# Hybrid transformer layer: windowed attention, gated linear attention and output projection

A Trainium2 kernel in Tile, and a series of changes to it. Each change is traced through the code, then its result is given.

The kernel walks the sequence in super-blocks of 1024 rows, each in two groups `g` of 512. `ln_T` transposes the normalised input, applies gain and bias and splits it into `hT_hi` and `hT_lo`, and `gemm` forms each product from three matmuls per `k` on split operands, with weights loaded, split and released through `pool_r` and `pool_w`. `gla_phase` runs `gates` and `unit` beside the next projections, `attn_phase` does the windowed attention, and `out_phase` adds the residual, the gated embedding and the last normalisation. The code is issued through `tick`, `defer` and side generators, while data waits between TensorE, VectorE, ScalarE, GPSIMD and the DMA queues follow the tiles that are written and read. Tiles share the slots of their tag, such as the 61 of tag `u`, and in `head` the order on VectorE, ScalarE and GPSIMD is the order of the code.

## The inputs

The reference program's inputs, by name, type and shape:

~~~text
x: float32 [1, 2048, 1024]
p: float32 [1, 1, 2048, 256]
ln_in_g: float32 [1024]
ln_in_b: float32 [1024]
w_in: float32 [1, 1024, 3600]
w_gla_gate: float32 [1, 16, 256]
b_gla_gate: float32 [1, 256]
rel_bias: float32 [1, 8, 257]
gla_norm_g: float32 [1, 4, 128]
w_out: float32 [1, 1024, 1024]
w_ple: float32 [1, 256, 1024]
w_ple_gate: float32 [1, 1024, 1024]
b_ple_gate: float32 [1, 1024]
ln_g: float32 [1, 1024]
ln_b: float32 [1, 1024]
~~~

## The kernel

This version passes the check below. Parts that the changes do not touch are left out, as marked.

~~~python
import heapq
from contextlib import ExitStack
import numpy as np
import concourse.bacc as bacc
import concourse.bass as bass
import concourse.tile as tile
from concourse import mybir
from concourse._compat import with_exitstack
from concourse.bass_utils import run_bass_kernel_spmd
import concourse._compat as _compat
def _quiet(msg, *args, **kwargs):
    kwargs.pop("level", None)
_compat.warn_once_per_call_stack = _quiet
_compat.log.warn_once_per_call_stack = _quiet
try:
    bass.log.warn_once_per_call_stack = _quiet
except Exception:
    pass
F32 = mybir.dt.float32
F32R = mybir.dt.float32r
I32 = mybir.dt.int32
AF = mybir.ActivationFunctionType
OP = mybir.AluOpType
AX = mybir.AxisListType
NEG = -1e30
ALPHA = 2.0 ** 0.25
NU = 61
DELAY = 1
LN_EPS = 1e-5
RMS_EPS = 1e-6
TAU_INV = 1.0 / 16.0
QSCALE = 0.125
@with_exitstack
def hymba_layer_kernel(
    ctx: ExitStack,
    tc: tile.TileContext,
    x: bass.AP,
    p: bass.AP,
    wi: bass.AP,
# ... lines 40 to 48 left out
):
    nc = tc.nc
    seq = x.shape[0]
    NSB = seq // 1024
    base = ctx.enter_context(tc.tile_pool(name="base", bufs=1))
    pool_w = ctx.enter_context(tc.tile_pool(name="pool_w", bufs=8))
    pool_r = ctx.enter_context(tc.tile_pool(name="pool_r", bufs=2))
    pool_u = ctx.enter_context(tc.tile_pool(name="pool_u", bufs=NU))
    pool_p = ctx.enter_context(tc.tile_pool(name="pool_p", bufs=5))
    pool_t = ctx.enter_context(tc.tile_pool(name="pool_t", bufs=4))
    small = ctx.enter_context(tc.tile_pool(name="small", bufs=4))
    dram = ctx.enter_context(tc.tile_pool(name="dram", bufs=1, space=bass.MemoryType.DRAM))
    pproj = ctx.enter_context(tc.tile_pool(name="pproj", bufs=2, space=bass.MemoryType.PSUM))
    ptp = ctx.enter_context(tc.tile_pool(name="ptp", bufs=1, space=bass.MemoryType.PSUM))
    def U(name, dt=F32):
        return pool_u.tile([128, 512], dt, name=name, tag="u")
    clock = {"t": 0, "n": 0}
    pend = []
    lazy = []
    sides = []
    def defer(n, fn, heap=pend):
        clock["n"] += 1
        heapq.heappush(heap, (clock["t"] + n, clock["n"], fn))
    def run_pend(limit, heap=pend):
        while heap and heap[0][0] <= limit:
            heapq.heappop(heap)[2]()
    def step(sd):
        try:
            w = next(sd["gen"])
            sd["due"] += (1 if w is None else w) * sd["scale"]
            sd["done"] += 1
            if sd["done"] == sd["limit"]:
                sd["over"] = True
        except StopIteration:
            sd["over"] = True
    def tick():
        clock["t"] += 1
        run_pend(clock["t"])
        run_pend(clock["t"], lazy)
        for sd in list(sides):
            while not sd["over"] and sd["due"] <= clock["t"]:
                step(sd)
    def set_side(gen, scale=1.0, delay=0.0, limit=None, carry=False):
        sides.append({"gen": gen, "scale": scale, "due": clock["t"] + 1 + delay, "done": 0,
                      "limit": limit, "over": False, "carry": carry})
    def end_sides(every=False):
        for sd in list(sides):
            while not sd["over"] and (every or not sd["carry"]):
                step(sd)
        sides[:] = [sd for sd in sides if not sd["over"]]
    def end_pend():
        run_pend(1 << 60)
# ... lines 101 to 103 left out
    ident = base.tile([128, 128], F32, name="ident")
    anti = base.tile([128, 128], F32, name="anti")
# ... lines 106 to 110 left out
    vecs = base.tile([128, 30], F32, name="vecs")
# ... lines 112 to 114 left out
    hbpg = base.tile([128, 8], F32, name="hbpg")
    nc.vector.tensor_scalar(hbpg, vecs[:, 16:24], 0.5, None, op0=OP.mult)
    nhalf = base.tile([128, 8], F32, name="nhalf")
    nc.vector.memset(nhalf, -0.5)
    state = [[base.tile([128, 128], F32, name=f"st{s}_{i}") for i in range(2)] for s in range(2)]
    for s in range(2):
        nc.vector.memset(state[s][0], 0.0)
    wgt = base.tile([128, 256], F32R, name="wgt")
    def copy_split(src, hi, lo, lo_eng):
        nc.vector.tensor_copy(hi, src)
        lo_eng.tensor_tensor(lo, src, hi.bitcast(F32), op=OP.subtract)
    def rstd_of(var, eps, n):
        v1 = small.tile([128, 4], F32, name="v1")
        nc.vector.tensor_scalar(v1[:, :n], var, eps, None, op0=OP.add)
        r = small.tile([128, 4], F32, name="rstd")
        nc.gpsimd.tensor_tensor(r[:, :n], v1[:, :n], nhalf[:, :n], op=OP.pow)
        return r
    def x_load(sb, g, blocks=range(4)):
        xs = []
        for b in blocks:
            t0 = sb * 1024 + g * 512 + b * 128
            xs.append([U("x"), U("x")])
            for hf in range(2):
                nc.sync.dma_start(xs[-1][hf], x[t0:t0 + 128, hf * 512:(hf + 1) * 512])
        return xs
    def pair_stat(sts):
        mv = small.tile([128, 2, 2], F32, name="bmv2")
        for b, st in enumerate(sts):
            nc.vector.bn_aggr(mv[:, b, :], st)
        return mv, rstd_of(mv[:, :len(sts), 1], LN_EPS, len(sts))
    def pair_nm(mv, r, n=2):
        nm = small.tile([128, 2], F32, name="nmr2")
        nc.vector.scalar_tensor_tensor(nm[:, :n], mv[:, :n, 0], -1.0, r[:, :n], op0=OP.mult, op1=OP.mult)
        return nm
    def x_stat(xs, blocks):
        sts = []
        for b in blocks:
            st = small.tile([128, 2, 6], F32, name="bst")
            for i, h in enumerate(xs[b]):
                nc.vector.bn_stats(st[:, i, :], h)
            sts.append(st)
            yield
        mr = pair_stat(sts)
        yield
        nm = pair_nm(*mr, len(sts))
        yield mr[1], nm
    def x_half(t, r, nm, b, eng):
        if eng is nc.scalar:
            nc.scalar.activation(t, t, AF.Identity, bias=nm[:, b:b + 1], scale=r[:, b:b + 1])
        else:
            eng.tensor_scalar(t, t, r[:, b:b + 1], nm[:, b:b + 1], op0=OP.mult, op1=OP.add)
    def x_norm(xs, on_act=False):
        for b in range(4):
            st = small.tile([128, 2, 6], F32, name="bst")
            for i, h in enumerate(xs[b]):
                nc.vector.bn_stats(st[:, i, :], h)
            mv = small.tile([128, 2], F32, name="bmv")
# ... lines 172 to 174 left out
            if on_act:
                nm = small.tile([128, 1], F32, name="nmr")
                nc.vector.scalar_tensor_tensor(nm, mv[:, 0:1], -1.0, r[:, 0:1], op0=OP.mult, op1=OP.mult)
            for t in xs[b]:
                if on_act:
                    nc.scalar.activation(t, t, AF.Identity, bias=nm, scale=r[:, 0:1])
                else:
                    nc.vector.tensor_scalar(t, t, mv[:, 0:1], r[:, 0:1], op0=OP.subtract, op1=OP.mult)
            yield
    def ln_T(g, xs, pst, blocks=range(4)):
        c0 = blocks[0] * 128
        c = slice(c0, c0 + 128 * len(blocks))
        for k in range(8):
            ps = pst()
            for b in blocks:
                nc.tensor.transpose(ps[:, b * 128:(b + 1) * 128],
                                    xs[b][k // 4][:, (k % 4) * 128:(k % 4 + 1) * 128], ident)
            t = U("t")
            nc.scalar.activation(t[:, c], ps[:, c], AF.Identity, bias=lnb[:, k:k + 1], scale=lng[:, k:k + 1])
            if c0 == 0:
                hT_hi[k][g] = U("hh", F32R)
                hT_lo[k][g] = U("hl", F32R)
            copy_split(t[:, c], hT_hi[k][g][:, c], hT_lo[k][g][:, c],
                       nc.vector if k % 2 or len(blocks) < 4 else nc.gpsimd)
            yield
    order = []
    keys = []
    wt = {}
    queued = []
    kept = {}
    def w_cols(i):
        return order[i].shape[1] * order[i].shape[2]
    def w_tile(pool, dt, i, name, tag="w"):
        return pool.tile([128, 1088], dt, name=name, tag=tag)[:, 0:w_cols(i)].rearrange(
            "p (k c) -> p k c", c=order[i].shape[2])
    def w_flat(t):
        return t.rearrange("p k c -> p (k c)").bitcast(F32)
    def first_use(i):
        return keys.index(keys[i]) == i
    def w_load(i, pool=pool_r, tag="r"):
        if i >= len(order) or i in wt or not first_use(i):
            return
        wt[i] = w_tile(pool, F32, i, "wraw", tag)
        queued.append(nc.sync.dma_start(wt[i], order[i]).ins)
    def w_fetch(i):
        wt[i] = w_tile(pool_w, F32R, i, "whi"), w_tile(pool_w, F32R, i, "wlo")
        for n in range(2):
            nc.sync.dma_start(w_flat(wt[i][n]), kept[keys[i]][n])
    def w_keep(i):
        if keys.count(keys[i]) > 1:
            kept[keys[i]] = d = dram.tile([2, 128, w_cols(i)], F32, name="wkept%d" % i)
            for n in range(2):
                nc.sync.dma_start(d[n], w_flat(wt[i][n]))
    def w_split(i, part=None):
        if i < len(order) and i not in wt and not first_use(i):
            w_fetch(i)
        if i not in wt or isinstance(wt[i], tuple) and len(wt[i]) == 2:
            return
        if part != "lo":
            raw = wt[i]
            hi = w_tile(pool_w, F32R, i, "whi")
            if part == "act":
                nc.scalar.activation(hi, raw, AF.Copy)
            else:
                nc.vector.tensor_copy(hi, raw)
            wt[i] = (raw, hi, None)
        if part in (None, "lo"):
            raw, hi, _ = wt[i]
            lo = w_tile(pool_w, F32R, i, "wlo")
            nc.gpsimd.tensor_tensor(lo, raw, hi.bitcast(F32), op=OP.subtract)
            wt[i] = (hi, lo)
            w_keep(i)
    def w_next(i):
        w_split(i)
        w_load(i + 2)
    def w_done(i):
        del wt[i]
        defer(DELAY, lambda: w_next(i + 4), lazy)
    def gemm(i, ks, c0, rhs, evac, last, cols=slice(0, 512), ps=None, lo_last=False):
        w_split(i)
        hi, lo = wt[i]
        if ps is None:
            ps = pproj.tile([128, 512], F32, name="proj")
        n = 3 * ks
        j = 0
        job = [[(k, hi, 0), (k, hi, 1), (k, lo, 0)] for k in range(ks)]
        if lo_last:
            job = [j[:2] for j in job] + [j[2:] for j in job]
# ... lines 263 to 270 left out
        if evac:
            defer(1, lambda: evac(ps))
    def h_rhs(g):
        return lambda k: (hT_hi[k][g], hT_lo[k][g])
    AQ, AK, AV, AG, GQ, GK, GV, GG = 0, 4, 8, 12, 16, 18, 20, 24
# ... lines 276 to 278 left out
    I = lambda *ns: [("i", n) for n in ns]
# ... lines 280 to 291 left out
    def take(n):
        c = cur[0]
        cur[0] += n
        return list(range(c, c + n))
    def load_rows():
        rows = []
        for i in range(2):
            for hf in range(2):
                t = pool_p.tile([128, 640], F32, name="rows", tag="p")
                nc.sync.dma_start(t[:, 0:512], bass.AP(
                    tensor=lnrow.tensor, offset=lnrow.offset + i * 1024 + hf * 512,
                    ap=[[0, 128], [1, 512]]))
                rows.append(t[:, 0:512])
        return rows
    def ln_store(sb, g, b, hf, y, rows, eng, mul=None):
        (mul or nc.vector).tensor_tensor(y, y, rows[hf], op=OP.mult)
        eng.tensor_tensor(y, y, rows[2 + hf], op=OP.add)
        ln_put(sb, g, b, hf, y)
    def ln_put(sb, g, b, hf, y):
        t0 = sb * 1024 + g * 512 + b * 128
        nc.sync.dma_start(out[t0:t0 + 128, hf * 512:(hf + 1) * 512], y)
    def ln_out(sb, g, rows, ys, pst):
        for b in range(4):
            st = small.tile([128, 2, 6], F32, name="bst")
# ... lines 316 to 324 left out
            mv = small.tile([128, 2], F32, name="bmv")
            nc.vector.bn_aggr(mv, st)
            nm = small.tile([128, 1], F32, name="nmu")
            nc.vector.tensor_scalar(nm, mv[:, 0:1], -1.0, None, op0=OP.mult)
            y = [U("ysb"), U("ysb")]
            for hf in range(2):
                nc.scalar.activation(y[hf], pss[hf], AF.Identity, bias=nm)
            r = rstd_of(mv[:, 1:2], LN_EPS, 1)
            yield
            yield
            for hf in range(2):
                nc.vector.scalar_tensor_tensor(y[hf], y[hf], r[:, 0:1], rows[hf],
                                               op0=OP.mult, op1=OP.mult)
                nc.gpsimd.tensor_tensor(y[hf], y[hf], rows[2 + hf], op=OP.add)
                ln_put(sb, g, b, hf, y[hf])
            yield
    def ln_last(sb, g, rows, ys, pst):
        st = [small.tile([128, 8, 6], F32, name="bst8") for _ in range(4)]
        y = [[U("ysb"), U("ysb")] for _ in range(4)]
        pss = {}
        def part(b, ks, ps):
            c = lambda k: slice(k % 4 * 128, k % 4 * 128 + 128)
            for k in ks:
                nc.tensor.transpose(ps[:, c(k)], ys[k][:, b * 128:(b + 1) * 128], ident)
            for k in ks:
                nc.vector.bn_stats(st[b][:, k, :], ps[:, c(k)])
        sc = {}
        def scale(b0):
            mv, r = pair_stat(st[b0:b0 + 2])
            nm = pair_nm(mv, r)
            for b in range(2):
                sc[b0 + b] = mv[:, b, 0:1], r[:, b:b + 1], nm[:, b:b + 1]
        def norm(b, hf):
            src = pss[b] if hf else y[b][0]
            nc.scalar.activation(y[b][hf], src, AF.Identity, bias=sc[b][2], scale=sc[b][1])
        def fin(b, hf, eng, mul=None):
            norm(b, hf)
            ln_store(sb, g, b, hf, y[b][hf], rows, eng, mul)
        for b in range(4):
            ps = pst(0)
            part(b, range(4), ps)
            nc.scalar.activation(y[b][0], ps, AF.Copy)
            yield 3
        yield 2
        for b in range(2):
            pss[b] = pst(0)
            part(b, range(4, 6), pss[b])
            yield 1
        yield 9
        for b in range(2):
            part(b, range(6, 8), pss[b])
            yield 1.5
        scale(0)
        yield 3
        fin(0, 1, nc.gpsimd)
        fin(0, 0, nc.gpsimd)
        yield 1
        for b in range(2, 4):
            pss[b] = pst(b - 2)
            part(b, range(4, 6), pss[b])
        fin(1, 0, nc.gpsimd, nc.gpsimd)
        yield 3.5
        norm(1, 1)
        yield 100
        TT = lambda eng, b, hf, i, op: eng.tensor_tensor(y[b][hf], y[b][hf], rows[2 * i + hf], op=op)
        for b in range(2, 4):
            part(b, [6], pss[b])
        TT(nc.vector, 1, 1, 0, OP.mult)
        for b in range(2, 4):
# ... lines 394 to 413 left out
    def silu_evac(ps, k, g, first):
        t = U("t")
        nc.scalar.activation(t, ps, AF.Tanh, scale=0.5)
        if first:
            mix[k][g] = U("mix")
            nc.vector.scalar_tensor_tensor(mix[k][g], t, 1.0, ps, op0=OP.add, op1=OP.mult)
        else:
            nc.vector.scalar_tensor_tensor(t, t, 1.0, ps, op0=OP.add, op1=OP.mult)
            nc.vector.scalar_tensor_tensor(mix[k][g], t, 0.5, mix[k][g], op0=OP.mult, op1=OP.mult)
    Fd = dram.tile([8, 64, 768], F32, name="relrows")
    khist = dram.tile([4, 2, 128, 512], F32, name="khist")
    vhist = dram.tile([2, 4, 2, 2, 128, 512], F32, name="vhist")
    def rel_load():
        ext = pool_t.tile([128, 6, 256], F32, name="ext", tag="t").rearrange("p a b -> p (a b)")[0:8, 0:768]
        nc.sync.dma_start(ext[:, 511:767], relr[:, 0:256])
        return ext
    def rel_rows(ext):
        nc.vector.memset(ext[:, 767:768], 0.0)
        nc.vector.tensor_copy(ext[:, 0:511], ext[:, 511:512].to_broadcast([8, 511]))
        nc.scalar.dma_start(Fd, ext[:, None, :].to_broadcast([8, 64, 768]))
    def gla_phase(sb):
        es = ExitStack()
        gps = es.enter_context(tc.tile_pool(name="glaps", bufs=1, space=bass.MemoryType.PSUM))
# ... lines 437 to 440 left out
        ps_tp = lambda: ptp.tile([128, 512], F32, name="tp")
        ps_kv = lambda: gps.tile([128, 512], F32, name="kvp")
        ins = {}
        def ev_q(u):
            def ev(ps):
                ins[u, "q"] = U("gq")
                nc.scalar.activation(ins[u, "q"], ps, AF.Copy, scale=QSCALE)
            return ev
        def ev_k(u):
            def ev(ps):
                ins[u, "k"] = U("gk")
                nc.scalar.activation(ins[u, "k"], ps, AF.Copy)
            return ev
        def gemm_v(i, u, b0, lo_last=False, last=False):
# ... lines 455 to 458 left out
            W = [wt[i + n] if nw > 256 else [t.rearrange("p (k a) c -> p k (a c)", a=2) for t in wt[i + n]]
# ... lines 460 to 465 left out
            for b in (b0, b0 + 1):
                if nw > 256 or b == b0:
                    ps = pproj.tile([128, 512], F32, name="proj")
# ... lines 469 to 487 left out
        def ev_vg(ps, u, b):
            v, gl = ins[u, "v"][b // 2][:, b % 2, :], ins[u, "g"]
            nc.scalar.activation(v, ps[:, 0:256], AF.Copy)
            nc.scalar.activation(gl[:, b * 16:b * 16 + 16], ps[:, 256:272], AF.Copy)
            if b == 3:
                defer(3, lambda: ev_g(u % 2, gl))
        def ev_g(g, gl):
            p2 = ps_tp()
            for b in range(4):
                nc.tensor.transpose(p2[0:16, b * 128:(b + 1) * 128], gl[:, b * 16:b * 16 + 16], ident)
            hl = glrT[g]
            nc.scalar.activation(hl[0:16, :], p2[0:16, :], AF.Copy)
            nc.scalar.activation(hl[64:80, :], p2[0:16, :], AF.Copy)
            nc.vector.tensor_tensor(hl[32:48, :], p2[0:16, :], hl[0:16, :].bitcast(F32), op=OP.subtract)
        half = [slice(0, 64), slice(64, 128)]
        gated = {}
        def gates(s, g):
            eL, en, L, kd = (U(n) for n in ("eL", "en", "L", "kd"))
            z = ps_tp()
            nc.tensor.matmul(z, lhsT=wgt[:, s * 128:(s + 1) * 128], rhs=glrT[g], start=True, stop=True)
            bg = bgate[:, s:s + 1]
            yield 1
            nc.scalar.activation(eL, z, AF.Abs, bias=bg)
            nc.scalar.activation(eL, eL, AF.Exp, scale=-1.0)
            nc.vector.tensor_scalar(en, z, bg, 0.0, op0=OP.add, op1=OP.min)
            yield 2
            nc.scalar.activation(eL, eL, AF.Ln, bias=1.0)
            yield 2.2
            nc.vector.tensor_tensor(en, en, eL, op=OP.subtract)
            nc.vector.tensor_tensor_scan(L, mask, en, 0.0, OP.mult, OP.add)
            yield 1.5
            nc.scalar.activation(eL, L, AF.Exp, scale=TAU_INV)
            nc.scalar.activation(en, L, AF.Exp, scale=-TAU_INV)
            Le = c42(L)[:, :, :, 63]
            W = small.tile([128, 4, 2], F32, name="W")
            nc.vector.tensor_tensor(W[:, :, 0], Le[:, :, 0], Le[:, :, 1], op=OP.add)
            nc.vector.tensor_copy(W[:, :, 1], Le[:, :, 1])
            dA = small.tile([128, 4, 2], F32, name="dA")
            yield 1.2
            kn = pool_t.tile([128, 6, 256], F32, name="kn", tag="t").rearrange(
                "p a b -> p (a b)")[:, 0:768].rearrange("p (b a t) -> p b a t", b=4, a=3)
            nc.vector.tensor_tensor(c42(kd), W[:, :, :, None].to_broadcast([128, 4, 2, 64]), c42(L),
                                    op=OP.subtract)
            nc.vector.tensor_tensor(kn[:, :, 1, :], Le[:, :, 0:1].to_broadcast([128, 4, 64]),
                                    c42(L)[:, :, 0, :], op=OP.subtract)
            nc.scalar.activation(dA[:, :, 0], W[:, :, 0], AF.Exp, scale=TAU_INV)
            nc.scalar.activation(dA[:, :, 1], Le[:, :, 0], AF.Exp, scale=TAU_INV)
            yield 1.5
            nc.scalar.activation(kd, kd, AF.Exp, scale=TAU_INV)
            nc.scalar.activation(kn[:, :, 1, :], kn[:, :, 1, :], AF.Exp, scale=TAU_INV)
            gated[s, g] = eL, en, kd, kn, dA
        def c42(t):
            return t.rearrange("p (b c t) -> p b c t", c=2, t=64)
        def unit(s, g, before):
            yield from before
            u = 2 * s + g
            q, k = ins.pop((u, "q")), ins.pop((u, "k"))
            v = ins.pop((u, "v"))
            eL, en, kd, kn, dA = gated.pop((s, g))
            qf, kf, qp, qn = (U(n) for n in ("qf", "kf", "qp", "qn"))
            nc.vector.tensor_tensor(kd, kd, k, op=OP.mult)
            nc.gpsimd.tensor_tensor(qf, q, eL, op=OP.mult)
            yield 1.5
            p2 = ps_kv()
            for b in range(4):
                nc.tensor.transpose(p2[:, b * 128:(b + 1) * 128], kd[:, b * 128:(b + 1) * 128], ident)
            kdT = U("kdT")
            nc.scalar.activation(kdT, p2, AF.Copy)
            nc.vector.tensor_tensor(kn[:, :, 0:3:2, :], c42(k), c42(en), op=OP.mult)
            nc.gpsimd.tensor_tensor(qn, q, en, op=OP.mult)
            yield 1.5
            nc.vector.tensor_tensor(kn[:, :, 1, :], kn[:, :, 1, :], c42(k)[:, :, 0, :], op=OP.mult)
            nc.gpsimd.tensor_tensor(kf, k, eL, op=OP.mult)
            yield 1.5
            kv = ps_kv()
            for b in range(4):
                for h, r in enumerate(half):
                    nc.tensor.matmul(kv[r, b * 128:(b + 1) * 128],
                                     lhsT=kdT[:, b * 128 + 64 * h:b * 128 + 64 * h + 64],
                                     rhs=v[b // 2][:, b % 2, h * 128:(h + 1) * 128], start=True, stop=True)
            kvs = U("kvs")
            nc.scalar.activation(kvs, kv, AF.Copy)
            sts = fixed("sts").rearrange("p (b d) -> p b d", d=128)
            st = [state[s][g], sts[:, 0, :], sts[:, 1, :], sts[:, 2, :], state[s][1 - g]]
            nc.vector.tensor_copy(c42(qp)[:, :, 0, :], c42(qf)[:, :, 0, :])
            nc.vector.tensor_tensor(c42(qp)[:, :, 1, :], c42(qf)[:, :, 1, :],
                                    dA[:, :, 1:2].to_broadcast([128, 4, 64]), op=OP.mult)
            for b in range(4):
                nc.vector.scalar_tensor_tensor(st[b + 1], st[b], dA[:, b, 0:1], kvs[:, b * 128:(b + 1) * 128],
                                               op0=OP.mult, op1=OP.add)
            yield 2
            C = [gps.tile([128, 4, 128], F32, name=f"CN{h}") for h in range(2)]
            N = [gps.tile([128, 4, 128], F32, name=f"O{h}")[:, :, 0:64] for h in range(2)]
            for b in range(4):
                t0 = b * 128
                for c, o, t in ((0, 0, 0), (2, 1, 1), (1, 0, 1)):
                    for h, r in enumerate(half):
                        nc.tensor.matmul(C[h][half[o], b, t * 64:t * 64 + 64], lhsT=kn[r, b, c, :],
                                         rhs=qf[r, t0 + t * 64:t0 + t * 64 + 64], start=True, stop=True)
                for o in range(2):
                    t1 = slice(t0 + o * 64, t0 + o * 64 + 64)
                    for h, r in enumerate(half):
                        nc.tensor.matmul(N[h][half[o], b, :], lhsT=kf[r, t1], rhs=qn[r, t1],
                                         start=True, stop=True)
            for h in range(2):
                nc.scalar.activation(att[h][half[0]], C[h][half[0]], AF.Copy)
                nc.scalar.activation(att[h][half[1], :, 64:128], C[h][half[1], :, 64:128], AF.Copy)
            for h in range(2):
                for o, r in enumerate(half):
# ... lines 597 to 601 left out
            O = [gps.tile([128, 4, 128], F32, name=f"O{h}") for h in range(2)]
            for b in range(4):
                for h, r in enumerate(half):
                    nc.tensor.matmul(O[h][:, b, :], lhsT=qp[r, b * 128:(b + 1) * 128], rhs=st[b][r, :],
                                     start=(b == 0), stop=False, skip_group_check=True)
            for b in range(4):
# ... lines 608 to 613 left out
        def tail(s, g, O):
# ... lines 615 to 619 left out
            for h in range(2):
                ss = small.tile([128, 4], F32, name="ss")
# ... lines 622 to 629 left out
            for h in range(2):
                p2 = gps.tile([128, 4, 128], F32, name=f"O{h}").rearrange("p a b -> p (a b)")
                for b in range(4):
                    nc.tensor.transpose(p2[:, b * 128:(b + 1) * 128], sq[h][:, b, :], ident)
                mix[4 + 2 * s + h][g] = U("mix")
                nc.scalar.activation(mix[4 + 2 * s + h][g], p2, AF.Copy,
                                     scale=gnorm[:, 2 * s + h:2 * s + h + 1])
                yield 2
# ... lines 638 to 640 left out
        def four(idx, s, g):
            u = 2 * s + g
            for b0 in (0, 2):
                gemm_v(idx[0], u, b0, last=(g == 1 and b0 == 2))
            gemm(idx[2], 8, 0, h_rhs(g), ev_q(u), g == 1)
            gemm(idx[3], 8, 0, h_rhs(g), ev_k(u), g == 1)
        def head(idx):
            names = ("O0", "O1", "tp")
            n = [0]
            def bank():
                n[0] += 1
                m = names[n[0] % 3]
                return ps_tp() if m == "tp" else gps.tile([128, 4, 128], F32, name=m).rearrange(
                    "p a b -> p (a b)")
            pss = [gps.tile([128, 4, 128], F32, name=f"CN{i}").rearrange("p a b -> p (a b)")
                    for i in range(2)]
            lo, hi = slice(0, 256), slice(256, 512)
            E = mybir.EngineType
            xs = edge["x0"]
            def side():
# ... lines 661 to 670 left out
                for r in (0, 32, 64):
                    r = slice(r, r + 16)
                    nc.vector.tensor_copy(wgt[r, :], wgr[r, :])
                nc.vector.tensor_tensor(wgt[r, :], wgr[r, :], wgt[r, :].bitcast(F32), op=OP.subtract)
                rel_rows(edge.pop("ext"))
                for _ in ln_T(1, edge["x"], bank):
                    yield 2
            with tc.manual_schedule(engines={E.DVE, E.Activation, E.Pool}):
                st = [x_stat(xs, (b,)) for b in range(2)]
                for _ in range(2):
                    next(st[0])
                next(st[1])
                r, nm = next(st[0])
                next(st[1])
                x_half(xs[0][0], r, nm, 0, nc.scalar)
                x_half(xs[0][1], r, nm, 0, nc.vector)
                r, nm = next(st[1])
                x_half(xs[1][0], r, nm, 0, nc.scalar)
                x_half(xs[1][1], r, nm, 0, nc.vector)
                w_split(0)
                for k, _ in enumerate(ln_T(0, xs, bank, range(0, 2))):
                    if k == 1:
                        w_split(1, "act")
                        w_split(1, "lo")
                w_split(2, "act")
                st = [x_stat(xs, (b,)) for b in (2, 3)]
                for _ in range(2):
                    next(st[0])
                next(st[1])
                v2 = next(st[0])
                x_half(xs[2][0], *v2, 0, nc.scalar)
                next(st[1])
                v = next(st[1])
                x_half(xs[3][0], *v, 0, nc.scalar)
                x_half(xs[2][1], *v2, 0, nc.vector)
                x_half(xs[3][1], *v, 0, nc.vector)
                w_split(2, "lo")
                w_split(3, "act")
                w_split(3, "lo")
                w_load(4)
                w_load(5)
                set_side(side(), delay=8, scale=0.9)
                gemm_v(idx[0], 0, 0, True)
                for m in (2, 3):
                    gemm(idx[m], 8, 0, h_rhs(0), None, False, lo, pss[m - 2], True)
                gemm_v(idx[0], 0, 2)
                for m in (2, 3):
                    gemm(idx[m], 8, 0, h_rhs(0), (ev_q, ev_k)[m - 2](0), False, hi, pss[m - 2])
                end_sides()
                end_pend()
        turn = [0]
        def ps_any():
            turn[0] += 1
            return gps.tile([128, 4, 128], F32, name=("CN0", "CN1", "O0", "O1")[turn[0] % 4]).rearrange(
                "p a b -> p (a b)")
        yield ps_any
        if sb:
            four(a, 0, 0)
        else:
            head(a)
        fixed = lambda name, dt=F32: pool_p.tile([128, 640], dt, name=name, tag="p")[:, 0:512]
        mask = fixed("smask")
        nc.gpsimd.memset(mask, 1.0)
        nc.gpsimd.memset(mask.rearrange("p (c t) -> p c t", t=64)[:, :, 0:1], 0.0)
        for h in range(2):
            t = fixed(f"att{h}")
            nc.gpsimd.memset(t, 0.0)
            att.append(t.rearrange("p (b t) -> p b t", b=4))
        end_sides()
        end_pend()
        set_side(unit(0, 0, gates(0, 0)))
        for idx, s, g in ((a, 0, 1), (b4, 1, 0), (b4, 1, 1)):
            early = gates(s, g)
            set_side(early, delay=14 if s else 21, carry=True)
            four(idx, s, g)
            end_sides()
            sides[:] = [sd_ for sd_ in sides if sd_["gen"] is not early]
            end_pend()
            set_side(unit(s, g, early))
# ... lines 750 to 755 left out
        def close():
            end_sides(True)
            es.close()
        edge["close"] = close
    def attn_phase(sb):
        es = ExitStack()
        aps = None
        Q = {}
        K = {}
        V = {}
# ... lines 766 to 781 left out
        def ev_k(pr, g):
            def ev(ps):
                for h in range(2):
                    K[pr, g, h] = t = U("k", F32R)
                    r = slice(64 * h, 64 * h + 64)
                    o = slice(64 - 64 * h, 128 - 64 * h)
                    nc.scalar.activation(t[r, :], ps[r, :], AF.Copy)
                    nc.vector.tensor_tensor(t[o, :], ps[r, :], t[r, :].bitcast(F32), op=OP.subtract)
                    if g == 1 and sb + 1 < NSB:
                        nc.sync.dma_start(khist[pr, h], t.bitcast(F32))
            return ev
        def gemm_v(i, pr, g, last):
            w_split(i)
            w_split(i + 1)
            W = [[t.rearrange("p (k a) c -> p k (a c)", a=2) for t in wt[i + n]] for n in range(2)]
            for bp in range(2):
                ps = pproj.tile([128, 512], F32, name="proj")
# ... lines 799 to 811 left out
        def ev_v(ps, pr, g, bp):
            p5 = ps.rearrange("p (b e h d) -> p b e h d", b=2, e=2, h=2)
            for e in range(2):
                t = U("v", F32R)
                t4 = t.rearrange("p (b h d) -> p b h d", b=2, h=2)
                nc.scalar.activation(t4[:, :, :, 0:64], p5[:, :, e], AF.Copy)
                nc.vector.tensor_tensor(t4[:, :, :, 64:128], p5[:, :, e],
                                        t4[:, :, :, 0:64].bitcast(F32), op=OP.subtract)
                if e == 0:
                    V[pr, g, bp] = t
                if e or g and sb + 1 < NSB:
                    nc.sync.dma_start(vhist[sb % 2, pr + e, g, bp], t.bitcast(F32))
        def v_load(pr, g, bp):
            V[pr, g, bp] = t = U("v", F32R)
            nc.sync.dma_start(t.bitcast(F32), vhist[(sb if g >= 0 else sb - 1) % 2, pr, g % 2, bp])
        def hist(pr, h):
            if sb == 0:
                return
            K[pr, -1, h] = t = U("k", F32R)
            nc.sync.dma_start(t.bitcast(F32), khist[pr, h])
            v_load(pr, -1, h)
        bias = {}
        def load_bias(pr, h):
            f = Fd[:]
            bias[pr, h] = t = pool_p.tile([128, 640], F32, name="bias", tag="p")
            nc.gpsimd.memset(t[64:128, 0:64], NEG)
            nc.gpsimd.memset(t[0:64, 576:640], NEG)
            with tc.issue_after(queued[-1]):
                for r0 in (0, 64):
                    nc.sync.dma_start(t[r0:r0 + 64, r0:r0 + 576], bass.AP(
                        tensor=f.tensor, offset=f.offset + (2 * pr + h) * 64 * 768 + 127,
                        ap=[[767, 64], [1, 576]]))
# ... lines 844 to 849 left out
        def blk(n):
            pr, g, h, qp, a = steps[n]
            i = sb * 8 + g * 4 + 2 * qp + a
            return i, min(i, 4) + 1
        def S(n):
# ... lines 855 to 859 left out
            ps = aps.tile([128, 1024], F32, name="S")
# ... lines 861 to 874 left out
            P = pool_p.tile([128, 640], F32, name="P", tag="p")
            s4 = small.tile([128, 4], F32, name="s4")
# ... lines 877 to 883 left out
        def norm(n):
            ncol = blk(n)[1] * 128
            P, s4 = st[n]
            nc.vector.reciprocal(s4[:, 3:4], s4[:, 2:3])
            nc.gpsimd.tensor_scalar(P[:, :ncol], P[:, :ncol], s4[:, 3:4], 1.0,
                                    op0=OP.mult, op1=OP.mult)
        def T(n):
            a = steps[n][4]
            i, nkb = blk(n)
            P, _ = st.pop(n)
            if a == 0:
                pts[n // 2] = (pool_t.tile([128, 6, 256], F32R, name="PTh", tag="t"),
                               pool_t.tile([128, 6, 256], F32R, name="PTl", tag="t"))
# ... lines 897 to 900 left out
            for b0 in range(0, nkb, 3):
                nb = min(3, nkb - b0)
                ps = aps.tile([128, 3, 128], F32, name="PT", bufs=2)
# ... lines 904 to 909 left out
        def PV(n):
# ... lines 911 to 913 left out
            if qp == 0:
                pvs[pr, g, h] = aps.tile([128, 512], F32, name="PV")
# ... lines 916 to 929 left out
        def fold(pr, g, h):
            pv = pvs.pop((pr, g, h))
            if h == 0:
                att[pr, g] = U("pvt")
            t = att[pr, g]
            r, o = slice(64 * h, 64 * h + 64), slice(64 - 64 * h, 128 - 64 * h)
            nc.scalar.activation(t[r, :], pv[o, :], AF.Copy)
            nc.vector.tensor_tensor(t[r, :], pv[r, :], t[r, :], op=OP.add)
            if h == 1:
                nc.vector.scalar_tensor_tensor(mix[pr][g], t, 0.5, mix[pr][g],
                                               op0=OP.mult, op1=OP.mult)
                del att[pr, g]
        def attn():
            N = len(steps)
# ... lines 944 to 963 left out
        def gate(i, pr, g):
            gemm(i, 8, 0, h_rhs(g), lambda ps: silu_evac(ps, pr, g, True), g == 1)
        for pr in range(4):
            odd = pr % 2
            idx = take(4)
            for g in range(2):
# ... lines 970 to 973 left out
                elif odd and g == 0:
                    set_side(run, limit=16, delay=4, scale=0.85)
                else:
                    set_side(run, limit=16, delay=0.5, scale=0.97)
                if odd and g == 0:
                    for n in range(2):
                        gate(idx[0], pr - 1, n)
                gemm(idx[odd], 8, 0, h_rhs(g), ev_k(pr, g), g == 1)
                if not odd:
                    gemm_v(idx[1], pr, g, g == 1)
                gemm(idx[3 - odd], 8, 0, h_rhs(g), ev_q(pr, g), g == 1)
# ... lines 985 to 989 left out
                if aps is None:
                    edge.pop("close")()
                    aps = es.enter_context(tc.tile_pool(name="attnps", bufs=1, space=bass.MemoryType.PSUM))
# ... lines 993 to 1000 left out
        end_sides()
        end_pend()
        es.close()
    mh = [[None, None] for _ in range(8)]
    ml = [[None, None] for _ in range(8)]
    def mix_split(g):
        for k in (4, 5, 0, 1, 2, 3, 6, 7):
            mh[k][g] = U("mh", F32R)
            if g == 1 and k < 4:
                ml[k][g] = pool_p.tile([128, 640], F32R, name="mlp", tag="p")[:, 0:512]
            else:
                ml[k][g] = U("ml", F32R)
            copy_split(mix[k][g], mh[k][g], ml[k][g], nc.gpsimd if k % 2 else nc.vector)
            yield
    edge = {}
    def out_phase(sb):
        es = ExitStack()
        ops = es.enter_context(tc.tile_pool(name="outps", bufs=1, space=bass.MemoryType.PSUM))
        ps_tq = lambda: ops.tile([128, 512], F32, name="tq", bufs=3)
        pT = {}
        ple = [None] * 8
        ys = [[None] * 8 for _ in range(2)]
        def p_T(g):
            big = lambda name, dt: pool_t.tile([128, 6, 256], dt, name=name, tag="t")
            pr_ = big("praw", F32)[:, 0:4, :]
# ... lines 1026 to 1031 left out
            for k in range(2):
# ... lines 1033 to 1036 left out
                c = slice(k * 512, (k + 1) * 512)
                nc.scalar.activation(h_[:, c], ps, AF.Copy)
                nc.vector.tensor_tensor(l_[:, c], ps, h_[:, c].bitcast(F32), op=OP.subtract)
                pT[k] = (h_[:, c], l_[:, c])
                yield
        def ev_r(s, g):
            def ev(ps):
                t = U("t")
                nc.vector.scalar_tensor_tensor(t, hT_hi[s][g].bitcast(F32), ALPHA, ps,
                                               op0=OP.mult, op1=OP.add)
                nc.vector.scalar_tensor_tensor(t, hT_lo[s][g].bitcast(F32), ALPHA, t,
                                               op0=OP.mult, op1=OP.add)
                nc.scalar.activation(hT_hi[s][g], t, AF.Copy)
                nc.vector.tensor_tensor(hT_lo[s][g], t, hT_hi[s][g].bitcast(F32), op=OP.subtract)
            return ev
        def ev_ple(s):
            def ev(ps):
                ple[s] = U("ple")
                nc.scalar.activation(ple[s], ps, AF.Copy)
            return ev
        def r_sum(s, g):
            y = ys[g][s] = U("y")
            nc.gpsimd.tensor_tensor(y, hT_hi[s][g].bitcast(F32), hT_lo[s][g].bitcast(F32), op=OP.add)
        def ev_y(s, g, cols=slice(0, 512)):
            def ev(ps):
                t = U("t")[:, cols]
                nc.scalar.activation(t, ps[:, cols], AF.Tanh, scale=0.5, bias=hbpg[:, s:s + 1])
                nc.vector.scalar_tensor_tensor(t, t, 1.0, ple[s][:, cols], op0=OP.add, op1=OP.mult)
                if ys[g][s] is not None:
                    y = ys[g][s][:, cols]
                    nc.vector.scalar_tensor_tensor(y, t, 0.5, y, op0=OP.mult, op1=OP.add)
                    return
                y = ys[g][s] = U("y")
# ... lines 1070 to 1086 left out
        for g in range(2):
# ... lines 1088 to 1092 left out
                def side():
                    yield from p_T(1)
                    if nxt:
                        yield from x_norm(xs, True)
                set_side(side(), scale=3)
            else:
                rows = load_rows()
                def side():
                    if nxt:
                        yield from ln_T(0, xs, ps_tq)
                        edge["x"] = x_load(sb + 1, 1)
                    yield from ln_out(sb, 0, rows, ys[0], ps_tq)
                    if nxt:
                        yield from x_norm(edge["x"], True)
                set_side(side(), scale=1.0 if nxt else 1.1)
                if not nxt:
                    bank = lambda n: ptp.tile([128, 512], F32, name="tp") if n else ps_tq()
# ... lines 1110 to 1117 left out
            def half(hf, s):
                c = slice(hf * 256, hf * 256 + 256)
                gemm(idx[s], 8, 0, h_rhs(g), ev_y(s, g, c), hf == 1, c)
            E = mybir.EngineType
# ... lines 1122 to 1147 left out
            def side(ps_tp=ps_any):
                yield from ln_T(1, edge["x"], ps_tp)
                yield from ln_out(*edge["out"], ps_tp)
# ... lines 1151 to 1155 left out
_INS = ["x", "p", "wi", "wv", "wo", "wpg", "wple", "vec", "lnrow", "relr", "wgate"]
# ... lines 1157 to 1159 left out
    def slabs(w):
        k, n = w.shape
        return c(w.reshape(k // 128, 128, n // 128, 128).transpose(2, 1, 0, 3))
# ... lines 1163 to 1183 left out
def build(ins, body):
    nc = bacc.Bacc("TRN2", target_bir_lowering=False, num_devices=1)
    args = [nc.dram_tensor(f"in_{n}_dram", ins[n].shape, mybir.dt.from_np(ins[n].dtype),
                           kind="ExternalInput").ap() for n in _INS]
    seq = ins["x"].shape[0]
    o = nc.dram_tensor("out_0_dram", (seq, 1024), F32, kind="ExternalOutput").ap()
    with tile.TileContext(nc) as tc:
        body(tc, *args, o)
    nc.finalize()
    return nc
def kernel(**inputs):
    ins = _layout(inputs)
    nc = build(ins, hymba_layer_kernel)
    r = run_bass_kernel_spmd(nc, [{f"in_{n}_dram": ins[n] for n in _INS}], core_ids=[0])
    return r.results[0]["out_0_dram"].reshape(1, -1, 1024)
~~~

## The check

Each version is built for the chip and then run in the instruction-level simulator with its race detector on. The run must end, and the outputs must be finite and agree with the reference within bounds. A version can fail by a data race (a PSUM bank conflict among them), a semaphore race, a deadlock, NaN or inf, wrong values, a read of memory that it has not written, or a refusal by the build. The simulator fills memory that was never written with NaN and refuses most reads of bytes that still belong to an earlier tile. Tile gives a tile its slot at its first write; tiles of one tag take their slots in the order in which the code first writes them, while other ready work may be reordered; a deadlock over slots is found when the kernel is built.

## Change 1, to the kernel above

~~~diff
--- before.py
+++ after.py
@@ -230,18 +230,18 @@
             w_fetch(i)
         if i not in wt or isinstance(wt[i], tuple) and len(wt[i]) == 2:
             return
-        if part != "lo":
+        if not isinstance(wt[i], tuple):
             raw = wt[i]
             hi = w_tile(pool_w, F32R, i, "whi")
-            if part == "act":
+            if part == "dve":
+                nc.vector.tensor_copy(hi, raw)
+            else:
                 nc.scalar.activation(hi, raw, AF.Copy)
-            else:
-                nc.vector.tensor_copy(hi, raw)
             wt[i] = (raw, hi, None)
         if part in (None, "lo"):
             raw, hi, _ = wt[i]
             lo = w_tile(pool_w, F32R, i, "wlo")
-            nc.gpsimd.tensor_tensor(lo, raw, hi.bitcast(F32), op=OP.subtract)
+            nc.vector.tensor_tensor(lo, raw, hi.bitcast(F32), op=OP.subtract)
             wt[i] = (hi, lo)
             w_keep(i)
     def w_next(i):
~~~

The change makes `w_split` copy `hi` on ScalarE unless `part` is "dve", subtract `lo` on VectorE, and make `hi` whenever `wt[i]` is not yet a tuple. Two things are to be checked: whether a "lo" call after an "act" call uses the `hi` already in `wt[i]`, and whether the order fixed by `manual_schedule` in `head` leaves no cyclic wait between ScalarE and VectorE.

`w_split(1, "act")` finds a raw tile in `wt[1]`, so it writes `whi` on ScalarE and stores `(raw, hi, None)`, a tuple of length 3. `w_split(1, "lo")` passes the early return, which asks for length 2, and skips the block under `if not isinstance(wt[i], tuple):`. It unpacks `raw, hi, _ = wt[i]` and subtracts that same `hi`. A later call meets length 2 and returns. Each weight gets one `whi` and one `wlo`, so weights 0 to 3 make 8 such tiles under tag `w`.

In `head`, ScalarE runs `x_half` on `xs[0][0]` and `xs[1][0]`, then `hi` of weight 0. VectorE runs `x_half` on `xs[0][1]` and `xs[1][1]`, then `lo` of weight 0. That `lo` waits for `hi`, and `hi` waits for its load and for the two ScalarE halves, whose statistics were issued before `lo`. For weights 1 to 3 the "act" call also stands before the "lo" call. Each wait of a `hi` or a `lo` on another engine points to earlier code, so no circle closes. Later weights are split from `w_next(i + 4)`, which `w_done(i)` defers after it has dropped weight `i`, so their slots too wait for earlier code.

Verdict: it passes the check.

Result: the version passed the check.

## Change 2, to the kernel above

~~~diff
--- before.py
+++ after.py
@@ -544,7 +544,8 @@
             q, k = ins.pop((u, "q")), ins.pop((u, "k"))
             v = ins.pop((u, "v"))
             eL, en, kd, kn, dA = gated.pop((s, g))
-            qf, kf, qp, qn = (U(n) for n in ("qf", "kf", "qp", "qn"))
+            qf, kf, qp = (U(n) for n in ("qf", "kf", "qp"))
+            qn = pool_t.tile([128, 6, 256], F32, name="qn", tag="t").rearrange("p a b -> p (a b)")[:, 0:512]
             nc.vector.tensor_tensor(kd, kd, k, op=OP.mult)
             nc.gpsimd.tensor_tensor(qf, q, eL, op=OP.mult)
             yield 1.5
~~~

The change takes `qn` in `unit` from `pool_t` under tag `t` in place of a `pool_u` tile, using the first 512 columns. Two things are to be checked: whether the four `t` slots serve `qn`, `kn` and the `kn` of the early `gates` in order of first write without a cyclic wait, and whether the `qn` view matches what the matmuls into `N` read.

`gates` first writes `kn` and `unit` first writes `qn`, both under tag `t` with 4 slots. The loop sets one `early = gates(s, g)` beside one running `unit`, and `end_sides()` finishes that unit before the next is set. The code thus has at most three such tiles in use: `kn` and `qn` of the unit and the early `kn`. At the start `ext` is read by `rel_rows`, inside `head`, before `gates(0, 0)`. A fifth first write waits for an older tile: `ext`, a tile of an earlier phase, or a `kn` or `qn` whose last readers are the matmuls into `C` and `N` of an earlier unit. These readers stand earlier in the code and need no later `t` tile. `PTh` and `PTl` come after `edge.pop("close")()`, which ends all sides, and `p_T` takes its `t` tiles in `out_phase`. No wait closes on itself.

The tile has 6 × 256 = 1536 fp32 columns, flattened and cut to 512. GPSIMD writes all 512 from `q` and `en`. The matmuls read `rhs=qn[r, t1]`, where `t1` ends at 384 + 64 + 64 = 512. Shape, type and written range match what `N` reads.

Verdict: it passes the check.

Result: the version passed the check.

## Change 3, on top of change 1

~~~diff
--- before.py
+++ after.py
@@ -195,7 +195,7 @@
                 hT_hi[k][g] = U("hh", F32R)
                 hT_lo[k][g] = U("hl", F32R)
             copy_split(t[:, c], hT_hi[k][g][:, c], hT_lo[k][g][:, c],
-                       nc.vector if k % 2 or len(blocks) < 4 else nc.gpsimd)
+                       nc.vector)
             yield
     order = []
     keys = []
@@ -241,7 +241,7 @@
         if part in (None, "lo"):
             raw, hi, _ = wt[i]
             lo = w_tile(pool_w, F32R, i, "wlo")
-            nc.vector.tensor_tensor(lo, raw, hi.bitcast(F32), op=OP.subtract)
+            nc.gpsimd.tensor_tensor(lo, raw, hi.bitcast(F32), op=OP.subtract)
             wt[i] = (hi, lo)
             w_keep(i)
     def w_next(i):
@@ -553,12 +553,10 @@
                 nc.tensor.transpose(p2[:, b * 128:(b + 1) * 128], kd[:, b * 128:(b + 1) * 128], ident)
             kdT = U("kdT")
             nc.scalar.activation(kdT, p2, AF.Copy)
-            nc.vector.tensor_tensor(kn[:, :, 0:3:2, :], c42(k), c42(en), op=OP.mult)
-            nc.gpsimd.tensor_tensor(qn, q, en, op=OP.mult)
             yield 1.5
-            nc.vector.tensor_tensor(kn[:, :, 1, :], kn[:, :, 1, :], c42(k)[:, :, 0, :], op=OP.mult)
-            nc.gpsimd.tensor_tensor(kf, k, eL, op=OP.mult)
-            yield 1.5
+            nc.vector.tensor_tensor(qn, q, en, op=OP.mult)
+            nc.vector.tensor_tensor(kf, k, eL, op=OP.mult)
+            yield 1
             kv = ps_kv()
             for b in range(4):
                 for h, r in enumerate(half):
~~~

The change puts `copy_split` in `ln_T` wholly on VectorE, returns the `lo` subtraction to GPSIMD, deletes the two `kn` product lines in `unit`, and moves `qn` and `kf` to VectorE. Two things are to be checked: whether `lo` is taken from the finished ScalarE `hi`, and whether all three rows of `kn` are written with their factor of `k` before the matmuls into `C`.

ScalarE writes `hi` with `nc.scalar.activation(hi, raw, AF.Copy)`, and `wt[i]` then holds it. GPSIMD's subtraction reads that same tile through `hi.bitcast(F32)`, later in the code, so it waits for the ScalarE write. The `lo` tiles hold the right residual.

`kn` is a view of 4 × 3 × 64 = 768 columns. `gates` writes only `kn[:, :, 1, :]`, 256 columns, with the difference and then its `AF.Exp`. The other 512 columns had one writer, the product into `kn[:, :, 0:3:2, :]`, and that line is deleted. In `unit` the first matmul into `C` takes `(c, o, t)` = (0, 0, 0), so at b = 0 it reads `lhsT=kn[r, b, c, :]` in row 0, which nothing has written.

A second fault is that row 1 has lost its multiplication by `k`. The tuple (1, 0, 1) stands third, after rows 0 and 2, so the unwritten row is read first. Whatever those columns held, `C` would be wrong, since no line forms their product of `k` and `en`.

Verdict: it reads memory that it has not written, or goes out of bounds.

Result: the version read memory that it had not written, or went out of bounds.

~~~text
RuntimeError: Attempt to read data for sbuf tensor kn_837 (id: 156) accessed memory that's uninitialized
~~~

## Change 4, to the kernel above

~~~diff
--- before.py
+++ after.py
@@ -546,8 +546,10 @@
             eL, en, kd, kn, dA = gated.pop((s, g))
             qf, kf, qp, qn = (U(n) for n in ("qf", "kf", "qp", "qn"))
             nc.vector.tensor_tensor(kd, kd, k, op=OP.mult)
-            nc.gpsimd.tensor_tensor(qf, q, eL, op=OP.mult)
-            yield 1.5
+            nc.vector.tensor_tensor(qf, q, eL, op=OP.mult)
+            yield 2
+            nc.vector.tensor_tensor(kn[:, :, 0:3:2, :], c42(k), c42(en), op=OP.mult)
+            nc.vector.tensor_tensor(kn[:, :, 1, :], kn[:, :, 1, :], c42(k)[:, :, 0, :], op=OP.mult)
             p2 = ps_kv()
             for b in range(4):
                 nc.tensor.transpose(p2[:, b * 128:(b + 1) * 128], kd[:, b * 128:(b + 1) * 128], ident)
~~~

The change moves the `qf` product in `unit` to VectorE, lengthens the following yield to 2, and inserts two `kn` products before the `kd` transposes. Two things are to be checked: whether `qf` is complete before `qp` and the matmuls into `C` read it, and whether `kn[:, :, 1, :]` has been multiplied by `k` exactly once when those matmuls read it.

VectorE writes `qf` from `q` and `eL` directly after the `kd` product. Its readers are the copy and the product into `qp`, and the matmuls into `C` with `rhs=qf[...]`. All of them stand several yields later in `unit`, and each waits for the write of the tile it reads. `qf` is complete for every reader.

`gates` leaves E = exp((Le − L)/16) of the first chunk in `kn[:, :, 1, :]`. The inserted line multiplies this in place by `c42(k)[:, :, 0, :]`, giving E·k. After `kdT` the old code still stands. Its product into `kn[:, :, 0:3:2, :]` writes k·en a second time from unchanged inputs, which does no harm. One yield later the old in-place line multiplies row 1 again, giving E·k·k.

The tuple (1, 0, 1) reads row 1 into `C[h][half[0], b, 64:128]`, the scores of first-chunk keys for second-chunk queries. `att[h][half[0]]` copies them. These cross-chunk scores carry k squared for every unit and block, so the values are wrong.

Verdict: it gives wrong values.

Result: the version gave wrong values.

~~~text
output 0 (1, 2048, 1024): relative error 5.319e-01 (under 2e-2 is asked for); farthest at (0, 1223, 176): -6.852235317230225 for 7.665360450744629
~~~
